# Attention output gain folded into the DVE normalisation, a flat gains tensor, a pairwise w_dn layout, and a later load of the small parameters

A Trainium2 kernel in raw Bass, reviewed for correctness before it was run.

## The reference

~~~python
import math
import jax, jax.numpy as jnp
from jax import lax
import numpy as np
D_MODEL = 1024
BATCH = 1
SEQ = 1024
DEPTH = 1
CHUNK = 64
MIX_WIDTH = D_MODEL
ATTN_WIDTH = MIX_WIDTH // 2
SSM_WIDTH = MIX_WIDTH - ATTN_WIDTH
HEAD_DIM = 64
N_HEADS = ATTN_WIDTH // HEAD_DIM
Q_BLOCK = 128
SSM_GROUP = 16
N_SSM_GROUPS = SSM_WIDTH // SSM_GROUP
SSM_STATE = 64
DT_MIN = 1e-3
DT_MAX = 1e-1
IN_WIDTH = 3 * ATTN_WIDTH + N_HEADS + SSM_WIDTH
N_EXPERTS = 32
TOP_K = 4
D_FF = D_MODEL
SWIGLU_LIMIT = 7.0
SWIGLU_ALPHA = 1.702
MOE_BLOCK = 128
PLE_DIM = 256
NORM_EPS = 1e-5
kernel_name = "hymba_s5_fox_moe_ple_encoder"
def rmsnorm(x, g):
    xf = x.astype(jnp.float32)
    y = xf * lax.rsqrt(jnp.mean(xf * xf, axis=-1, keepdims=True) + NORM_EPS)
    return (y * g.astype(jnp.float32)).astype(x.dtype)
def forgetting_attention(q, k, v, log_f):
    b, s, h, dh = q.shape
    n_blk = s // Q_BLOCK
    c_t = jnp.cumsum(log_f, axis=1).transpose(0, 2, 1)
    c_blocks = c_t.reshape(b, h, n_blk, Q_BLOCK).transpose(2, 0, 1, 3)
    q_blocks = q.reshape(b, n_blk, Q_BLOCK, h, dh).transpose(1, 0, 2, 3, 4)
    key_pos = jnp.arange(s)
    scale = dh ** -0.5
    def one_block(args):
        i, q_i, c_i = args
        q_pos = i * Q_BLOCK + jnp.arange(Q_BLOCK)
        logits = jnp.einsum('bqhd,bkhd->bhqk', q_i, k,
                            preferred_element_type=jnp.float32) * scale
        logits = logits + c_i[..., :, None] - c_t[..., None, :]
        logits = jnp.where(key_pos[None, :] <= q_pos[:, None], logits, -jnp.inf)
        w = jax.nn.softmax(logits, axis=-1)
        return jnp.einsum('bhqk,bkhd->bqhd', w.astype(v.dtype), v)
    out = lax.map(one_block, (jnp.arange(n_blk), q_blocks, c_blocks))
    return out.transpose(1, 0, 2, 3, 4).reshape(b, s, h, dh)
def s5_mixer(u, lam_re, lam_im, log_dt, b_re, b_im, c_re, c_im, d_skip, w_glu, b_glu):
    bsz, s, _ = u.shape
    f32 = jnp.float32
    uf = u.astype(f32).reshape(bsz, s, N_SSM_GROUPS, SSM_GROUP)
    dt = jnp.exp(log_dt.astype(f32))[:, None]
    lr = lam_re.astype(f32)
    li = lam_im.astype(f32)
    mag = jnp.exp(lr * dt)
    ab_re = mag * jnp.cos(li * dt)
    ab_im = mag * jnp.sin(li * dt)
    den = lr * lr + li * li
    nr = ab_re - 1.0
    z_re = (nr * lr + ab_im * li) / den
    z_im = (ab_im * lr - nr * li) / den
    br = b_re.astype(f32)
    bi = b_im.astype(f32)
    bb_re = z_re[..., None] * br - z_im[..., None] * bi
    bb_im = z_re[..., None] * bi + z_im[..., None] * br
    bu_re = jnp.einsum('bsgc,gpc->bsgp', uf, bb_re)
    bu_im = jnp.einsum('bsgc,gpc->bsgp', uf, bb_im)
    a_re = jnp.broadcast_to(ab_re, (1, s) + ab_re.shape)
    a_im = jnp.broadcast_to(ab_im, (1, s) + ab_im.shape)
    def combine(e1, e2):
        a1r, a1i, b1r, b1i = e1
        a2r, a2i, b2r, b2i = e2
        return (a2r * a1r - a2i * a1i,
                a2r * a1i + a2i * a1r,
                a2r * b1r - a2i * b1i + b2r,
                a2r * b1i + a2i * b1r + b2i)
    _, _, x_re, x_im = lax.associative_scan(combine, (a_re, a_im, bu_re, bu_im), axis=1)
    y = (jnp.einsum('bsgp,gcp->bsgc', x_re, c_re.astype(f32))
         - jnp.einsum('bsgp,gcp->bsgc', x_im, c_im.astype(f32)))
    y = y.reshape(bsz, s, SSM_WIDTH) + d_skip.astype(f32) * u.astype(f32)
    g = jax.nn.gelu(y)
    out = g * jax.nn.sigmoid(g @ w_glu.astype(f32) + b_glu.astype(f32))
    return out.astype(u.dtype)
def clamped_swiglu(gu):
    gate = jnp.minimum(gu[:, :D_FF], SWIGLU_LIMIT)
    up = jnp.clip(gu[:, D_FF:], -SWIGLU_LIMIT, SWIGLU_LIMIT)
    return gate * jax.nn.sigmoid(SWIGLU_ALPHA * gate) * (up + 1.0)
def moe_ffn(h, w_router, b_router, w_gu, b_gu, w_dn, b_dn):
    t, d = h.shape
    logits = (h @ w_router + b_router).astype(jnp.float32)
    top_val, top_idx = lax.top_k(logits, TOP_K)
    gates = jax.nn.softmax(top_val, axis=-1)
    n_assign = t * TOP_K
    flat_e = top_idx.reshape(-1)
    flat_tok = jnp.broadcast_to(jnp.arange(t, dtype=jnp.int32)[:, None], (t, TOP_K)).reshape(-1)
    flat_g = gates.reshape(-1)
    order = jnp.argsort(flat_e)
    se = flat_e[order]
    stok = flat_tok[order]
    sg = flat_g[order]
    counts = jnp.bincount(flat_e, length=N_EXPERTS)
    starts = jnp.cumsum(counts) - counts
    padded = (counts + MOE_BLOCK - 1) // MOE_BLOCK * MOE_BLOCK
    pad_end = jnp.cumsum(padded)
    pad_start = pad_end - padded
    dest = pad_start[se] + jnp.arange(n_assign) - starts[se]
    cap = n_assign + N_EXPERTS * MOE_BLOCK
    n_blocks = cap // MOE_BLOCK
    row_tok = jnp.full((cap,), t, dtype=jnp.int32).at[dest].set(stok)
    row_gate = jnp.zeros((cap,), jnp.float32).at[dest].set(sg)
    blk_expert = jnp.minimum(
        jnp.searchsorted(pad_end, jnp.arange(n_blocks) * MOE_BLOCK, side='right'),
        N_EXPERTS - 1)
    h_pad = jnp.concatenate([h, jnp.zeros((1, d), h.dtype)], axis=0)
    def expert_block(args):
        e, toks = args
        xb = h_pad[toks]
        act = clamped_swiglu(xb @ w_gu[e] + b_gu[e])
        return act @ w_dn[e] + b_dn[e]
    y = lax.map(expert_block, (blk_expert, row_tok.reshape(n_blocks, MOE_BLOCK)))
    y = y.reshape(cap, d) * row_gate[:, None].astype(y.dtype)
    return jnp.zeros((t + 1, d), y.dtype).at[row_tok].add(y)[:t]
def setup_inputs(seed: int = 0) -> dict:
    key = jax.random.key(seed)
    ks = jax.random.split(key, 32)
    f32 = jnp.float32
    nrm = lambda k, shape, scale: jax.random.normal(k, shape, f32) * scale
    G, P, C = N_SSM_GROUPS, SSM_STATE, SSM_GROUP
    x = nrm(ks[0], (BATCH, SEQ, D_MODEL), 1.0)
    p = nrm(ks[1], (DEPTH, BATCH, SEQ, PLE_DIM), 1.0)
    norm_mix_g = 1.0 + nrm(ks[2], (DEPTH, D_MODEL), 0.02)
    w_in = nrm(ks[3], (DEPTH, D_MODEL, IN_WIDTH), D_MODEL ** -0.5)
    b_f = jnp.linspace(1.0, 6.0, N_HEADS, dtype=f32)[None, :] + nrm(ks[4], (DEPTH, N_HEADS), 0.1)
    lam_re = -0.5 + nrm(ks[5], (DEPTH, G, P), 0.01)
    lam_im = jnp.broadcast_to(math.pi * jnp.arange(P, dtype=f32), (DEPTH, G, P)) + nrm(ks[6], (DEPTH, G, P), 0.01)
    log_dt = jax.random.uniform(ks[7], (DEPTH, G), f32, math.log(DT_MIN), math.log(DT_MAX))
    b_re = nrm(ks[8], (DEPTH, G, P, C), (2 * C) ** -0.5)
    b_im = nrm(ks[9], (DEPTH, G, P, C), (2 * C) ** -0.5)
    c_re = nrm(ks[10], (DEPTH, G, C, P), (2 * P) ** -0.5)
    c_im = nrm(ks[11], (DEPTH, G, C, P), (2 * P) ** -0.5)
    d_skip = nrm(ks[12], (DEPTH, SSM_WIDTH), 1.0)
    w_glu = nrm(ks[13], (DEPTH, SSM_WIDTH, SSM_WIDTH), SSM_WIDTH ** -0.5)
    b_glu = nrm(ks[14], (DEPTH, SSM_WIDTH), 0.01)
    attn_out_g = 1.0 + nrm(ks[15], (DEPTH, ATTN_WIDTH), 0.02)
    ssm_out_g = 1.0 + nrm(ks[16], (DEPTH, SSM_WIDTH), 0.02)
    w_out = nrm(ks[17], (DEPTH, MIX_WIDTH, D_MODEL), MIX_WIDTH ** -0.5)
    norm_ffn_g = 1.0 + nrm(ks[18], (DEPTH, D_MODEL), 0.02)
    w_router = nrm(ks[19], (DEPTH, D_MODEL, N_EXPERTS), D_MODEL ** -0.5)
    b_router = nrm(ks[20], (DEPTH, N_EXPERTS), 0.01)
    w_gu = nrm(ks[21], (DEPTH, N_EXPERTS, D_MODEL, 2 * D_FF), D_MODEL ** -0.5)
    b_gu = nrm(ks[22], (DEPTH, N_EXPERTS, 2 * D_FF), 0.01)
    w_dn = nrm(ks[23], (DEPTH, N_EXPERTS, D_FF, D_MODEL), D_FF ** -0.5)
    b_dn = nrm(ks[24], (DEPTH, N_EXPERTS, D_MODEL), 0.01)
    norm_ple_g = 1.0 + nrm(ks[25], (DEPTH, D_MODEL), 0.02)
    w_ple_gate = nrm(ks[26], (DEPTH, D_MODEL, D_MODEL), D_MODEL ** -0.5)
    w_ple_proj = nrm(ks[27], (DEPTH, PLE_DIM, D_MODEL), PLE_DIM ** -0.5)
    norm_final_g = 1.0 + nrm(ks[28], (D_MODEL,), 0.02)
    return {"x": x, "p": p, "norm_mix_g": norm_mix_g, "w_in": w_in, "b_f": b_f,
            "lam_re": lam_re, "lam_im": lam_im, "log_dt": log_dt,
            "b_re": b_re, "b_im": b_im, "c_re": c_re, "c_im": c_im,
            "d_skip": d_skip, "w_glu": w_glu, "b_glu": b_glu,
            "attn_out_g": attn_out_g, "ssm_out_g": ssm_out_g, "w_out": w_out,
            "norm_ffn_g": norm_ffn_g, "w_router": w_router, "b_router": b_router,
            "w_gu": w_gu, "b_gu": b_gu, "w_dn": w_dn, "b_dn": b_dn,
            "norm_ple_g": norm_ple_g, "w_ple_gate": w_ple_gate, "w_ple_proj": w_ple_proj,
            "norm_final_g": norm_final_g}
def reference(x, p, norm_mix_g, w_in, b_f, lam_re, lam_im, log_dt, b_re, b_im, c_re, c_im,
              d_skip, w_glu, b_glu, attn_out_g, ssm_out_g, w_out, norm_ffn_g,
              w_router, b_router, w_gu, b_gu, w_dn, b_dn,
              norm_ple_g, w_ple_gate, w_ple_proj, norm_final_g):
    bsz, s, d = x.shape
    split_at = [ATTN_WIDTH, 2 * ATTN_WIDTH, 3 * ATTN_WIDTH, 3 * ATTN_WIDTH + N_HEADS]
    for i in range(DEPTH):
        h = rmsnorm(x, norm_mix_g[i])
        proj = h @ w_in[i]
        q, k, v, f_logit, u = jnp.split(proj, split_at, axis=-1)
        q = q.reshape(bsz, s, N_HEADS, HEAD_DIM)
        k = k.reshape(bsz, s, N_HEADS, HEAD_DIM)
        v = v.reshape(bsz, s, N_HEADS, HEAD_DIM)
        log_f = jax.nn.log_sigmoid(f_logit.astype(jnp.float32) + b_f[i].astype(jnp.float32))
        attn = forgetting_attention(q, k, v, log_f).reshape(bsz, s, ATTN_WIDTH)
        ssm = s5_mixer(u, lam_re[i], lam_im[i], log_dt[i], b_re[i], b_im[i], c_re[i], c_im[i],
                       d_skip[i], w_glu[i], b_glu[i])
        mixed = jnp.concatenate([rmsnorm(attn, attn_out_g[i]), rmsnorm(ssm, ssm_out_g[i])], axis=-1)
        x = x + mixed @ w_out[i]
        h = rmsnorm(x, norm_ffn_g[i]).reshape(bsz * s, d)
        x = x + moe_ffn(h, w_router[i], b_router[i], w_gu[i], b_gu[i], w_dn[i], b_dn[i]).reshape(bsz, s, d)
        gate = jax.nn.sigmoid(rmsnorm(x, norm_ple_g[i]) @ w_ple_gate[i])
        x = x + gate * (p[i] @ w_ple_proj[i])
    return rmsnorm(x, norm_final_g)
_drawn_inputs = setup_inputs
def setup_inputs(seed=0):
    import zlib
    import numpy as np
    out = dict(_drawn_inputs(seed))
    spreads = {}
    factors = {'lam_re': 64.0,
     'b_glu': 6.499,
     'b_gu': 8.0,
     'b_dn': 8.0,
     'norm_ple_g': 50.784,
     'norm_final_g': 7.464,
     'b_re': 2.867,
     'c_im': 2.769}
    for name, (base, spread) in spreads.items():
        noise = np.random.default_rng([zlib.crc32(name.encode()), seed]).standard_normal(out[name].shape)
        drawn = base * np.exp(spread * noise) if base else spread * noise
        out[name] = __import__('jax').numpy.asarray(drawn.astype(out[name].dtype))
    for name, factor in factors.items():
        out[name] = (out[name] * factor).astype(out[name].dtype)
    return out
~~~

## The kernel before

This version passed the check below.

Parts that the change does not touch are left out, as marked.

~~~python
from contextlib import ExitStack
import math
import numpy as np
import concourse.bass as bass
from concourse import mybir
ALU = mybir.AluOpType
ACT = mybir.ActivationFunctionType
F32 = mybir.dt.float32
BF16 = mybir.dt.bfloat16
I32 = mybir.dt.int32
U32 = mybir.dt.uint32
AX_X = mybir.AxisListType.X
P = 128
D = 1024
T = 1024
KT = D // P
HEADS, DH = 8, 64
QT = T // P
CH = 8
NCH = T // CH
SSW = 512
SC = 16
NG = SSW // SC
GP = NG // 2
NB = 4
GB = GP // NB
E = 32
TOPK = 4
W = 256
FT = 8
MAXPASS = E + T * TOPK // W
ROWS = T * TOPK
EPS = 1e-5
WIDTHS = tuple(range(P, W + 1, 8))
FAR = 1e30
O_GMIX, O_GFFN, O_GPLE, O_GATT, O_GSSM, O_BGLU = 0, 8, 16, 24, 28, 32
O_LR, O_LI, O_LDT = 36, 52, 68
O_BR, O_BI, O_CR, O_CI = 84, 340, 596, 852
N_SMALL = 1108
O_ID, O_TRI, O_IOTA, O_PIDX, O_TID, O_MA = 0, 128, 256, 384, 385, 393
N_CONST = 521
PROJ = ([("u", t) for t in range(8)] + [("v", t) for t in range(8)] + [("f", n) for n in range(2)]
        + [("k", m, n) for m in range(4) for n in range(2)] + [("q", m, n) for m in range(4) for n in range(2)])
PIECES = [(k, b) for b in range(NB) for k in ("prep", "state", "out")]
PIECE_AFTER = {}
# ... lines 46 to 51 left out
TILES = [(h, i) for h in range(HEADS) for i in (0, 7, 1, 6, 2, 5, 3, 4)]
LONG = [sum(i >= 4 for _, i in TILES[:s + 1]) for s in range(len(TILES))]
def build(nc, x_cm, x_tm, pT, small, consts, b_f, d_skipT, b_router, gains, w_in, w_glu, w_out,
          w_router, w_gu, w_dn, b_exp, w_ple_gate, w_ple_proj, out, hs, ys):
    with ExitStack() as ctx:
        sem = {}
        def S(name):
            if name not in sem:
                sem[name] = ctx.enter_context(nc.semaphore(name))
            return sem[name]
        base = (nc.sbuf_base + 127) // 128 * 128
        R_Q = base
        R_H = R_Q + 32768
        R_K = R_H + 32768
        R_V = R_K + 32768
        R_PT = R_V + 16640
        R_U = R_PT + 18432
        R_S = R_U + 16384
        R_C = R_S + 48640
# ... lines 71 to 78 left out
        ps = ctx.enter_context(nc.psum_tensor("ps", [P, 8, 512], F32))
# ... lines 80 to 152 left out
        p1 = at("p1", [P, 576], F32, o); o += 2304
        p2 = at("p2", [P, 576], F32, o); o += 2304
        assert o <= R_C
        wglu = at("wglu", [P, 4, 512], F32, R_S)
        gel = at("gel", [P, NG, CH, SC], F32, R_S + 8192)
        gtm = at("gtm", [P, CH, NG, SC], F32, R_S + 24576)
        gT = at("gT", [P, 4, T], F32, R_K)
        ssmT = at("ssmT", [P, 4, T], F32, R_K + 16384)
        sqs = at("sqs", [P, 4, T], F32, R_S + 8192)
        sgl = at("sgl", [P, 2, 512], F32, R_S + 24576)
        osg = at("osg", [P, 2, 512], F32, R_S + 28672)
        gffn = at("gffn", [P, D], F32, R_S + 40960)
        rss = at("rss", [P, 8], F32, R_S + 40960 + 4096)
        wout = at("wout", [P, KT, D], F32, R_V)
        x1 = at("x1", [P, 8, D], F32, R_Q)
        hn = at("hn", [P, 8, D], F32, R_S + 8192)
        h2T = at("h2T", [P, 2, KT, P], F32, R_K)
        wr = at("wr", [P, KT, 32], F32, R_U)
        o = R_U + 1024
        lg = at("lg", [P, 8, 32], F32, o); o += 1024
        m8 = at("m8", [P, 8, 8], F32, o); o += 256
        i8 = at("i8", [P, 8, 8], U32, o); o += 256
        idxf = at("idxf", [P, 8 * TOPK], F32, o); o += 128
        ex4 = at("ex4", [P, 8, TOPK], F32, o); o += 128
        sm4 = at("sm4", [P, 8], F32, o); o += 32
# ... lines 178 to 215 left out
        o = R_U
        yg = at("yg", [P, 2, TOPK, D], F32, o); o += 32768
        xnT = at("xnT", [P, 2, KT, P], F32, o); o += 8192
        ot = at("ot", [P, 2, D], F32, o); o += 8192
        sgp = at("sgp", [P, D], F32, o); o += 4096
        sqj = at("sqj", [P, D], F32, o); o += 4096
        assert o <= R_C
        def v_at(h):
            return min(h * (DH + 1), HEADS * (DH + 1) - P)
        block = ctx.enter_context(nc.Block())
        @block.sync
        def _(sp):
            sp.dma_start(par[:, :], small).then_inc(S("par_ld"), 16)
            for k in range(KT):
                if k == KT // 2:
                    sp.dma_start(w_u[:, :, :], w_in[:, :, 1544:2056]).then_inc(S("wu_ld"), 16)
                sp.dma_start(hT[:, k, :], x_cm[:, k, :]).then_inc(S(f"in_ld{k}"), 16)
            sp.dma_start(w_v[:, :, :], w_in[:, :, 1024:1536]).then_inc(S("wv_ld"), 16)
            sp.dma_start(wf[:, :, :], w_in[:, :, 1536:1544]).then_inc(S("wf_ld"), 16)
            sp.dma_start(w_k[:, :, :], w_in[:, :, 512:1024]).then_inc(S("wk_ld"), 16)
            sp.wait_ge(S("pj_mm"), 8)
            sp.dma_start(w_q[:, :, :], w_in[:, :, 0:512]).then_inc(S("wq_ld"), 16)
            def toeplitz(b):
                sp.wait_ge(S("kd_ready"), b + 1)
                for t in range(CH):
                    sp.dma_start(toep[SC * t:SC * t + SC, :, SC * t:P], ksb[:, :, 0:P - SC * t]).then_inc(S("tp_ld"), 16)
            toeplitz(0)
            toeplitz(1)
            sp.wait_ge(S("cum_ready"), 1)
            sp.wait_ge(S("aug_k"), 1)
            sp.dma_start(kA[65:66, :, :], zf[:, :]).then_inc(S("c_ld"), 16)
            toeplitz(2)
            sp.wait_ge(S("aug_q"), 1)
            sp.dma_start(qA[64:65, :, :], azf[:, :]).then_inc(S("cq_ld"), 16)
            toeplitz(3)
            sp.wait_ge(S("sy_mm"), NB)
            sp.dma_start(wglu[:, :, :], w_glu).then_inc(S("glu_ld"), 16)
            sp.dma_start(gffn[:, :], gains[:, 0, :]).then_inc(S("glu_ld"), 16)
            sp.wait_ge(S("s_mm"), len(TILES))
            sp.dma_start(x1[:, :, :], x_tm).then_inc(S("out_ld"), 16)
            sp.wait_ge(S("pv_mm"), len(TILES))
            sp.dma_start(wout[:, :, :], w_out).then_inc(S("out_ld"), 16)
            sp.wait_ge(S("gt_mm"), 8)
            sp.dma_start(wr[:, :, :], w_router).then_inc(S("out_ld"), 16)
            for t in range(8):
                sp.wait_ge(S("hn_ready"), t + 1)
                sp.dma_start(hs[t * P:t * P + P, :], hn[:, t, :]).then_inc(S("hs_st"), 16)
            sp.wait_ge(S("tab_ready"), 1)
            sp.dma_start(passrow[0:1, :], passtab[0:MAXPASS + 2, :]).then_inc(S("tab_ld"), 16)
            sp.wait_ge(S("tab_ld"), 16)
            npass = sp.value_load(passrow[0:1, 3:4], min_val=T * TOPK // W, max_val=MAXPASS)
            def wait_at(name, value):
                sp.wait_ge(S(name), value)
                sp.sem_inc(S("sp_passed"), 1)
            def table(b):
                e = sp.value_load(passrow[0:1, bass.ds(4 * b, 1)], min_val=0, max_val=E - 1)
                return e
            def gu_chunk(e, f):
                sp.dma_start(wg[:, f], w_gu[bass.ds(e, 1), f].rearrange("o p k g m -> (o p) k g m")).then_inc(S(f"in_ld{f}"), 16)
            def dn_chunk(e, j):
                sp.dma_start(wd[:, 2 * j:2 * j + 2], w_dn[bass.ds(e, 1), 2 * j:2 * j + 2].rearrange("o d p k m -> (o p) d k m")
                             ).then_inc(S(f"dn_ld{j}"), 16)
            sp.wait_ge(S("rt_mm"), 8)
            sp.wait_ge(S("rt_evac"), 8)
            e0 = table(0)
            sp.wait_ge(S("id_mm"), 1)
            for f in range(FT):
                gu_chunk(e0, f)
            for j in range(KT // 2):
                dn_chunk(e0, j)
            with sp.Fori(1, npass) as b:
                e = table(b)
                for f in range(FT):
                    wait_at("gu_mm", b * FT - FT + f + 1)
                    gu_chunk(e, f)
                for j in range(KT // 2):
                    wait_at("dn_mm", b * KT - KT + 2 * j + 2)
                    dn_chunk(e, j)
            wait_at("gu_mm", npass * FT)
            sp.dma_start(wpp[:, :, :], w_ple_proj).then_inc(S("wpp_ld"), 16)
            sp.dma_start(ppT[:, :, :, :], pT).then_inc(S("wpp_ld"), 16)
            sp.dma_start(grow[:, :, :], gains[:, 1:3, :]).then_inc(S("wp_ld"), 16)
            sp.dma_start(wpg[:, :, :], w_ple_gate).then_inc(S("wp_ld"), 16)
            for t in range(8):
                sp.wait_ge(S("o_ready"), t + 1)
                sp.dma_start(out[:, t, :], ot[:, t % 2, :]).then_inc(S(f"o_st{t % 2}"), 16)
            sp.wait_ge(S("o_st0"), 64)
            sp.wait_ge(S("o_st1"), 64)
        @block.gpsimd
        def _(pool):
            g = nc.gpsimd
            chain = [0]
            def link(ins):
                chain[0] += 1
# ... lines 310 to 316 left out
            link(g.memset(toep[:, :, :], 0.0))
            pool.wait_ge(S("par_ld"), 16)
            pool.wait_ge(S("small_ld"), 80)
            cr = par[:, O_CR:O_CR + GP * SC].rearrange("p (g c) -> p g c", c=SC)
# ... lines 321 to 396 left out
            e0 = pool.value_load(passrow[0:1, 0:1], min_val=0, max_val=E - 1)
            pool.dma_start(bin_[:, :], b_exp[bass.ds(e0, 1)].rearrange("o p c -> (o p) c")).then_inc(S("be_ld"), 16)
            pool.sem_inc(S("y_free"), 1)
            def wait_at(name, value):
                pool.wait_ge(S(name), value)
                pool.sem_inc(S("pool_passed"), 1)
            def gather_pass(b, ahead):
                n_then = pool.value_load(passrow[0:1, bass.ds(4 * b + 4 * ahead + 2, 1)], min_val=0, max_val=W)
                wait_at("xp_mm", 2 * b + 2 * ahead)
                wait_at("xp2_mm", 2 * b + 2 * ahead)
                g.tensor_copy(rowc[:, :], rowid[:, bass.ds(2 * b + 2 * ahead, 2)]).then_inc(S("rowc_ready"), 1)
                wait_at("rowc_ready", b + ahead + 1)
                gather(0)
# ... lines 410 to 414 left out
            with pool.Fori(0, npass) as b:
# ... lines 416 to 418 left out
                wait_at("be_used", b + 1)
                pool.dma_start(bin_[:, :], b_exp[bass.ds(e, 1)].rearrange("o p c -> (o p) c")).then_inc(S("be_ld"), 16)
                gather_pass(b, 2)
                wait_at("y_evac", b * KT + KT + 3)
                with pool.If(n > P):
                    pool.dma_start(ys[bass.ds(r0, W), :].rearrange("(a p) d -> p a d", p=P), yb[:, :, :]).then_inc(S("y_st"), 16)
                with pool.Else():
                    pool.dma_start(ys[bass.ds(r0, P), :], yb[:, 0, :]).then_inc(S("y_st"), 16)
                pool.wait_ge(S("y_st"), b * 16 + 16)
                pool.sem_inc(S("y_free"), 1)
# ... lines 429 to 440 left out
        def _(act):
# ... lines 442 to 450 left out
            def piece(kind, b):
                if kind == "prep":
                    act.wait_ge(S("ut_mm"), b + 1)
                    a.activation(ugT[:, :, :], ps[:, 0:2, :].rearrange("p b (s j) -> p (b s) j", j=NCH), ACT.Copy).then_inc(S("ut_evac"), 1)
                    act.wait_ge(S("bt_mm"), b + 1)
                    a.activation(bm_r[:, :, :], ps[:, 6, :].rearrange("p (s j) -> p s j", j=P), ACT.Copy)
                    a.activation(bm_i[:, :, :], ps[:, 7, :].rearrange("p (s j) -> p s j", j=P), ACT.Copy).then_inc(S("bt_evac"), 1)
                    act.wait_ge(S("kk_mm"), b + 1)
                    a.activation(ksb[:, :, :].rearrange("p (g s) j -> p s g j", s=2), ps[0:SC, 0:2, :].rearrange("p s (g j) -> p s g j", j=NCH), ACT.Copy).then_inc(S("k_evac"), 1)
                if kind == "out":
                    act.wait_ge(S("sy_mm"), b + 1)
# ... lines 462 to 465 left out
            def s5_angles():
                act.wait_ge(S("par_ld"), 16)
                act.wait_ge(S("small_ld"), 80)
                a.activation(cf[:, 0, :], par[:, O_LDT:O_LDT + GP], ACT.Exp).then_inc(S("dt_ready"), 1)
                act.wait_ge(S("ang_ready"), 1)
                a.activation(cf[:, 2, :], cf[:, 1, :], ACT.Exp)
# ... lines 472 to 474 left out
            for i, un in enumerate(PROJ):
# ... lines 476 to 479 left out
                if un[0] == "u":
                    a.activation(u[:, :, un[1], :], ps[:, bank, :].rearrange("p (g c) -> p g c", c=SC), ACT.Copy,
                                 scale=rtok[:, un[1]:un[1] + 1]).then_inc(S("pj_evac"), 1)
                    if un[1] == 3:
                        s5_angles()
                elif un[0] == "v":
                    a.activation(vA[:, un[1], :, 0:DH], ps[:, bank, :].rearrange("p (h d) -> p h d", d=DH), ACT.Copy,
                                 scale=rtok[:, 8 + un[1]:9 + un[1]]).then_inc(S("pj_evac"), 1)
                elif un[0] == "f":
                    if un[1] == 0:
                        act.wait_ge(S("rtok_mm"), 1)
                        a.activation(kA[64:66, :, :].rearrange("p h t -> p (h t)"), ones[64:66, 0:1].to_broadcast([2, HEADS * T]),
                                     ACT.Copy).then_inc(S("aug_k"), 1)
                    if un[1] == 1:
                        act.wait_ge(S("lf_in"), 1)
                        a.activation(azf[:, :], azf[:, :], ACT.Exp, scale=-1.0).then_inc(S("act_chain"), 1)
                        act.wait_ge(S("act_chain"), 1)
                        a.activation(azf[:, :], azf[:, :], ACT.Ln, bias=1.0).then_inc(S("lf_out"), 1)
                if un == ("k", 3, 1):
                    act.wait_ge(S("c_ld"), 16)
                    act.wait_ge(S("pj_mm"), i + 1)
                    a.activation(qA[64:66, :, :].rearrange("p h t -> p (h t)"), ones[64:66, 0:1].to_broadcast([2, HEADS * T]),
                                 ACT.Copy).then_inc(S("aug_q"), 1)
                if i in PIECE_AFTER:
                    piece(*PIECE_AFTER[i])
            def exp(s):
# ... lines 506 to 512 left out
                a.activation(probs[:, s % 2, 0:(i + 1) * P], ps[:, slot:slot + 2, :].rearrange("p b n -> p (b n)")[:, 0:(i + 1) * P],
                             ACT.Exp, bias=low[:, s % 4:s % 4 + 1], scale=-1.0).then_inc(S("exp_done"), 1)
            def first_keys(s):
                _, i = TILES[s]
                n = min(i + 1, 4)
                act.wait_ge(S("pa_mm"), s + 1)
                if s >= 2:
                    act.wait_ge(S("pv_mm"), s - 1)
                a.activation(probT[:, s % 2, 0:n, :], ps[:, 4, 0:n * P].rearrange("p (k q) -> p k q", q=P), ACT.Copy).then_inc(S("pa_evac"), 1)
            exp(0)
            exp(1)
            for s in range(len(TILES)):
# ... lines 525 to 527 left out
                if s == len(TILES) // 2:
                    act.wait_ge(S("gel_in"), 1)
                    a.activation(gel[:, :, :, :].rearrange("p g t c -> p (g t c)"), gel[:, :, :, :].rearrange("p g t c -> p (g t c)"), ACT.Tanh, scale=math.sqrt(2 / math.pi)).then_inc(S("gel_th"), 1)
            for t in range(8):
                act.wait_ge(S("gt_mm"), t + 1)
                a.activation(gT[:, :, t * P:t * P + P], ps[:, t % 4, :].rearrange("p (c j) -> p c j", c=4), ACT.Copy).then_inc(S("gt_evac"), 1)
            act.wait_ge(S("pv_evac"), len(TILES))
            for i in range(QT):
                a.activation(attnT[:, i // 2, 512 * (i % 2):512 * (i % 2) + 512], attn[:, i, :], ACT.Square, accum_out=ssum[:, i:i + 1]).then_inc(S("as_ready"), 1)
            act.wait_ge(S("am_ready"), 1)
            a.activation(ssum[:, :], ssum[:, :], ACT.Sqrt).then_inc(S("ad_ready"), 1)
            for n in range(8):
                co, hf = n // 2, n % 2
                act.wait_ge(S("gl_mm"), n + 1)
                a.activation(sgl[:, n % 2, :], ps[:, 4 + n % 2, :], ACT.Sigmoid, bias=par[:, O_BGLU + co:O_BGLU + co + 1]).then_inc(S("gl_sig"), 1)
                act.wait_ge(S("gl_out"), n + 1)
                a.activation(sqs[:, co, hf * 512:hf * 512 + 512], osg[:, n % 2, :], ACT.Square)
                a.activation(ssmT[:, co, hf * 512:hf * 512 + 512], osg[:, n % 2, :], ACT.Copy,
                             scale=par[:, O_GSSM + co:O_GSSM + co + 1]).then_inc(S("ssm_ready"), 1)
            for i in range(QT):
                act.wait_ge(S("at_mm"), i + 1)
                for c in range(4):
                    ins = a.activation(attnT[:, c, i * P:i * P + P], ps[:, i % 4, c * P:c * P + P], ACT.Copy,
                                       scale=par[:, O_GATT + c:O_GATT + c + 1])
                ins.then_inc(S("at_evac"), 1)
            act.wait_ge(S("sm_ready"), 1)
            a.activation(rss[:, :], rss[:, :], ACT.Sqrt).then_inc(S("sd2_ready"), 1)
            def ffn_norm(t):
                act.wait_ge(S("x1_ready"), t + 1)
                a.activation(hn[:, t, :], x1[:, t, :], ACT.Square, accum_out=ssum[:, t:t + 1]).then_inc(S("row_sq"), 1)
                act.wait_ge(S("row_ms"), t + 1)
                a.activation(ssum[:, t:t + 1], ssum[:, t:t + 1], ACT.Sqrt).then_inc(S("row_sd"), 1)
            def router_in(t):
                act.wait_ge(S("ht_mm"), t + 1)
                a.activation(h2T[:, t % 2, :, :].rearrange("p k j -> p (k j)"), ps[:, 4:6, :].rearrange("p b n -> p (b n)"),
                             ACT.Copy).then_inc(S("ht_evac"), 1)
            for t in range(8):
                ffn_norm(t)
# ... lines 566 to 570 left out
            def xt_half(a_, turned, done, count):
                for j in range(2):
                    act.wait_ge(S(turned), count + j + 1)
                    a.activation(xT[:, 4 * j:4 * j + 4, a_ * P:a_ * P + P], ps[:, 6 - 2 * a_ + j, :].rearrange("p (k q) -> p k q", q=P),
                                 ACT.Copy).then_inc(S(done), 1)
            def xt_rows(n, count):
                xt_half(0, "xp_mm", "xt_evac", count)
# ... lines 578 to 582 left out
            def y_out(d, count):
                act.wait_ge(S("yt_mm"), count)
                a.activation(yb[:, :, d * P:d * P + P], ps[:, 4 + d % 2, 0:W].rearrange("p (a d) -> p a d", a=2),
                             ACT.Copy).then_inc(S("y_evac"), 1)
            act.wait_ge(S("hs_st"), 16 * 8)
            xt_rows(act.value_load(passrow[0:1, 2:3], min_val=0, max_val=W), 0)
            act.sem_inc(S("y_evac"), 2)
            with act.Fori(0, npass) as b:
                n_next = act.value_load(passrow[0:1, bass.ds(4 * b + 6, 1)], min_val=0, max_val=W)
                for f in range(FT):
                    act.wait_ge(S("g_ready"), b * FT + f + 1)
                    a.activation(sg[:, f % 2, :], gb[:, f % 2, :], ACT.Sigmoid, scale=1.702).then_inc(S("sig_ready"), 1)
                    if f == 0:
                        y_out(KT - 1, b * KT + 2)
# ... lines 597 to 606 left out
            def gate_in(t):
                act.wait_ge(S("nt_mm"), t + 1)
                a.activation(xnT[:, t % 2, :, :].rearrange("p k j -> p (k j)"), ps[:, 0:2, :].rearrange("p b n -> p (b n)"),
                             ACT.Copy).then_inc(S("nt_evac"), 1)
            def ple_gate(t, n):
                act.wait_ge(S("pg_mm"), 2 * t + n + 1)
# ... lines 613 to 615 left out
            def fin_norm(t):
                act.wait_ge(S("x3_half"), 2 * t + 2)
                a.activation(sqj[:, :], x1[:, t, :], ACT.Square, accum_out=rstd[:, t:t + 1]).then_inc(S("zs_ready"), 1)
                act.wait_ge(S("zm_ready"), t + 1)
                a.activation(rstd[:, t:t + 1], rstd[:, t:t + 1], ACT.Sqrt).then_inc(S("zd_ready"), 1)
            for i in range(16):
                act.wait_ge(S("pp_mm"), i + 1)
                a.activation(ple_in[:, i // 2, 512 * (i % 2):512 * (i % 2) + 512], ps[:, 4 + i % 4, :], ACT.Copy).then_inc(S("pp_evac"), 1)
            ple_norm(0)
            gate_in(0)
# ... lines 626 to 635 left out
        def _(dve):
# ... lines 637 to 645 left out
            C = lambda i: cf[:, i, :]
# ... lines 647 to 748 left out
            def batch_scan(b):
# ... lines 750 to 768 left out
                v.tensor_tensor(xs_r[:, :, 1:NCH], v_r[:, :, 0:NCH - 1], v_i[:, :, 0:NCH - 1], ALU.subtract).then_inc(S("xr_ready"), 1)
            dve.wait_ge(S("par_ld"), 16)
            for k in range(KT):
                dve.wait_ge(S("sq_ready"), k + 1)
                v.tensor_scalar(hT[:, k, :], hT[:, k, :], par[:, O_GMIX + k:O_GMIX + k + 1], None, ALU.mult).then_inc(S("h_ready"), 1)
            dve.wait_ge(S("sq_mm"), KT)
            for n in range(2):
# ... lines 776 to 781 left out
            link(v.reciprocal(rbh[:, :], rbh[:, :]))
            dve.wait_ge(S("par_ld"), 16)
            dve.wait_ge(S("small_ld"), 80)
            v.tensor_copy(ident_b[:, :], ident)
            dve.wait_ge(S("par_ld"), 16)
            dve.wait_ge(S("small_ld"), 80)
            link(v.tensor_copy(mask_qk[:, :], mask_f[:, :]))
# ... lines 789 to 791 left out
            for i, un in enumerate(PROJ):
                bank = 2 + i % 4
                if un[0] == "f":
                    if un[1] == 0:
                        dve.wait_ge(S("par_ld"), 16)
                        dve.wait_ge(S("small_ld"), 80)
                        dve.wait_ge(S("pj_mm"), i)
# ... lines 799 to 801 left out
                    link(v.tensor_tensor(zh, ps[0:8, bank, :], rbh[64 * un[1]:64 * un[1] + 8, :], ALU.mult))
                    v.tensor_scalar(zh, zh, bf[:, 0:1], None, ALU.add).then_inc(S("pj_evac"), 1)
                    if un[1] == 1:
                        dve.wait_ge(S("pj_evac"), i + 1)
# ... lines 806 to 808 left out
                        link(v.tensor_tensor_scan(zf[:, :], one8[:, :], azf[:, :], 0.0, ALU.mult, ALU.add))
                        v.tensor_scalar(azf[:, :], zf[:, :], -1.0, None, ALU.mult).then_inc(S("cum_ready"), 1)
                if un[0] in "kq":
                    dst = kA if un[0] == "k" else qA
# ... lines 813 to 843 left out
            def head_out(s):
# ... lines 845 to 849 left out
                    dve.wait_ge(S("pv_evac"), s - 1)
                link(v.reciprocal(rden[:, s % 2:s % 2 + 1], acc[:, DH:DH + 1]))
                v.tensor_scalar(attn[:, i, DH * h:DH * h + DH], acc[:, 0:DH], rden[:, s % 2:s % 2 + 1], None, ALU.mult).then_inc(S("pv_evac"), 1)
            row_low(0)
            row_low(1)
            for s in range(len(TILES)):
                if s + 2 < len(TILES):
                    row_low(s + 2)
                last_keys(s)
                if s >= 1:
                    head_out(s - 1)
            head_out(len(TILES) - 1)
            dve.wait_ge(S("as_ready"), QT)
            v.tensor_scalar(ssum[:, :], ssum[:, :], 1.0 / 512, EPS, ALU.mult, ALU.add).then_inc(S("am_ready"), 1)
            dve.wait_ge(S("ad_ready"), 1)
            link(v.reciprocal(rstd[:, :], ssum[:, :]))
            for i in range(QT):
                v.tensor_scalar(attn[:, i, :], attn[:, i, :], rstd[:, i:i + 1], None, ALU.mult).then_inc(S("an_ready"), 1)
            def add_squares(n):
                co, hf = n // 2, n % 2
                dve.wait_ge(S("ssm_ready"), n + 1)
                if n >= 4:
                    dve.wait_ge(S("sqs_ready"), n - 3)
                half = sqs[:, 0, hf * 512:hf * 512 + 512]
                v.tensor_tensor(half, half, sqs[:, co, hf * 512:hf * 512 + 512], ALU.add).then_inc(S("sqs_ready"), 1)
            for n in range(8):
                co, hf = n // 2, n % 2
                dve.wait_ge(S("gl_sig"), n + 1)
                if n >= 2:
                    dve.wait_ge(S("ssm_ready"), n - 1)
# ... lines 880 to 893 left out
            def norm_rows(t):
# ... lines 895 to 899 left out
                link(v.reciprocal(rstd[:, t:t + 1], ssum[:, t:t + 1]))
                v.scalar_tensor_tensor(hn[:, t, :], x1[:, t, :], rstd[:, t:t + 1], gffn[:, :], ALU.mult, ALU.mult).then_inc(S("hn_ready"), 1)
            def logits(t):
                dve.wait_ge(S("rt_mm"), t + 1)
                link(v.tensor_tensor(lg[:, t, :], ps[:, 6 + t % 2, 0:32], brt[:, :], ALU.add))
                link(v.max(m8[:, t, :], lg[:, t, :]))
                v.max_index(i8[:, t, :], m8[:, t, :], lg[:, t, :]).then_inc(S("rt_evac"), 1)
                dve.wait_ge(S("rt_evac"), t + 1)
                ix = idxf[:, TOPK * t:TOPK * t + TOPK]
                link(v.tensor_copy(ix, i8[:, t, 0:TOPK]))
                link(v.tensor_tensor(oh[:, t, :, :], ix.unsqueeze(2).to_broadcast([P, TOPK, 32]),
                                     iota32.unsqueeze(1).to_broadcast([P, TOPK, 32]), ALU.is_equal))
                v.tensor_reduce(sel[:, t, :], oh[:, t, :, :].rearrange("p k e -> p e k"), AX_X, ALU.add).then_inc(S("sel_ready"), 1)
            dve.wait_ge(S("out_ld"), 48)
            dve.wait_ge(S("glu_ld"), 32)
            dve.wait_ge(S("par_ld"), 16)
            dve.wait_ge(S("small_ld"), 80)
            dve.wait_ge(S("gt_mm"), 8)
            for t in range(8):
                resid(t, 0)
                resid(t, 1)
                norm_rows(t)
                if t >= 1:
                    logits(t - 1)
            logits(7)
            v.tensor_tensor(ex4[:, :, :], m8[:, :, 0:TOPK], m8[:, :, 0:1].to_broadcast([P, 8, TOPK]), ALU.subtract).then_inc(S("top_ready"), 1)
            dve.wait_ge(S("sel_ready"), 8)
            dve.wait_ge(S("cnt_mm"), 1)
            R = lambda i: rt[:, i, :]
# ... lines 929 to 988 left out
            with dve.Fori(0, npass) as b:
                dve.wait_ge(S("be_ld"), b * 16 + 16)
                dve.wait_ge(S("yt_evac"), b * KT + 2)
                v.tensor_copy(bcur[:, 0:24], bin_[:, :])
                v.tensor_scalar(bcur[:, 24:32], bin_[:, 8:16], 1.0, None, ALU.add).then_inc(S("be_used"), 1)
                dve.wait_ge(S("be_used"), b + 1)
                def glu_out(f):
                    dve.wait_ge(S("sig_ready"), b * FT + f + 1)
                    v.tensor_tensor(tb[:, f % 2, :], gb[:, f % 2, :], sg[:, f % 2, :], ALU.mult).then_inc(S("tb_ready"), 1)
                    dve.wait_ge(S("tb_ready"), b * FT + f + 1)
                    v.scalar_tensor_tensor(actT[:, f, :], ub[:, f % 2, :], -6.0, tb[:, f % 2, :],
                                           ALU.max, ALU.mult).then_inc(S("act_ready"), 1)
                for f in range(FT):
                    dve.wait_ge(S("gu_mm"), b * FT + f + 1)
                    if f >= 2:
                        dve.wait_ge(S("act_ready"), b * FT + f - 1)
                    v.tensor_scalar(gb[:, f % 2, :], ps[:, f % 2, 0:W], bcur[:, f:f + 1], 7.0, ALU.add, ALU.min).then_inc(S("g_ready"), 1)
                    v.tensor_scalar(ub[:, f % 2, :], ps[:, f % 2, W:2 * W], bcur[:, 24 + f:25 + f], 8.0, ALU.add, ALU.min).then_inc(S("gu_evac"), 1)
                    dve.wait_ge(S("gu_evac"), b * FT + f + 3)
                    glu_out(f)
                for d in range(KT):
                    dve.wait_ge(S("dn_mm"), b * KT + d + 1)
                    dve.wait_ge(S("yt_mm"), b * KT + d + 1)
                    v.tensor_scalar(yT[:, d % 2, :], ps[:, 2 + d % 2, 0:W], bcur[:, 16 + d:17 + d], None, ALU.add).then_inc(S("yt_evac"), 1)
            def combine(t):
                dve.wait_ge(S(f"yg_ld{t % 2}"), 16 * TOPK * (t // 2 + 1))
# ... lines 1015 to 1025 left out
                if t >= 2:
                    dve.wait_ge(S("nt_mm"), t - 1)
                v.scalar_tensor_tensor(xn[:, t % 2, :], x1[:, t, :], ssum[:, t:t + 1], grow[:, 0, :], ALU.mult, ALU.mult).then_inc(S("xn_ready"), 1)
            def finish(t):
                for n in range(2):
# ... lines 1031 to 1034 left out
                dve.wait_ge(S("zs_ready"), t + 1)
                v.tensor_scalar(rstd[:, t:t + 1], rstd[:, t:t + 1], 1.0 / D, EPS, ALU.mult, ALU.add).then_inc(S("zm_ready"), 1)
                dve.wait_ge(S("zd_ready"), t + 1)
                link(v.reciprocal(rstd[:, t:t + 1], rstd[:, t:t + 1]))
# ... lines 1039 to 1050 left out
        def _(pe):
# ... lines 1052 to 1205 left out
                if s >= 1:
                    values(s - 1)
            values(len(TILES) - 1)
            pe.wait_ge(S("gel_out"), 1)
            pe.wait_ge(S("exp_done"), len(TILES))
            for t in range(8):
                if t >= 4:
                    pe.wait_ge(S("gt_evac"), t - 3)
                for c in range(4):
                    ins = m.transpose(ps[:, t % 4, c * P:c * P + P], gtm[:, t, 8 * c:8 * c + 8, :].rearrange("p g c -> p (g c)"), ident)
                ins.then_inc(S("gt_mm"), 1)
            pe.wait_ge(S("gt_evac"), 8)
            pe.wait_ge(S("glu_ld"), 32)
            pe.wait_ge(S("pv_evac"), len(TILES))
            for n in range(8):
                co, hf = n // 2, n % 2
                if n >= 2:
                    pe.wait_ge(S("gl_sig"), n - 1)
                for k in range(4):
                    ins = m.matmul(ps[:, 4 + n % 2, :], wglu[:, k, co * P:co * P + P], gT[:, k, hf * 512:hf * 512 + 512],
                                   start=(k == 0), stop=(k == 3))
                ins.then_inc(S("gl_mm"), 1)
            for i in range(QT):
                pe.wait_ge(S("an_ready"), i + 1)
                if i >= 4:
                    pe.wait_ge(S("at_evac"), i - 3)
                for c in range(4):
                    ins = m.transpose(ps[:, i % 4, c * P:c * P + P], attn[:, i, c * P:c * P + P], ident)
# ... lines 1234 to 1256 left out
            def route(t):
# ... lines 1258 to 1262 left out
                ins.then_inc(S("rt_mm"), 1)
            pe.wait_ge(S("at_evac"), QT)
            pe.wait_ge(S("out_ld"), 48)
            pe.wait_ge(S("sm_ready"), 1)
# ... lines 1267 to 1330 left out
            with pe.Fori(0, npass) as b:
                pe.wait_ge(S("xt_evac"), b * 2 + 2)
                pe.wait_ge(S("xt2_evac"), b * 2 + 2)
                def gate_up(w):
                    for f in range(FT):
                        pe.wait_ge(S(f"in_ld{f}"), b * 16 + 32)
                        pe.wait_ge(S("gu_evac"), b * FT + f + 1)
                        for g_ in range(2):
                            for k in range(KT):
# ... lines 1340 to 1349 left out
                def down(w):
                    for d in range(KT):
# ... lines 1352 to 1354 left out
                        for f in range(FT):
                            if d == 0:
                                pe.wait_ge(S("act_ready"), b * FT + f + 1)
                            ins = m.matmul(ps[:, 2 + d % 2, 0:w], wd[:, d, f, :], actT[:, f, 0:w], start=(f == 0), stop=(f == FT - 1))
                        ins.then_inc(S("dn_mm"), 1)
# ... lines 1360 to 1381 left out
            def gate(t, n):
# ... lines 1383 to 1388 left out
                ins.then_inc(S("pg_mm"), 1)
            pe.wait_ge(S("wp_ld"), 32)
            turn_tail(0)
            for t in range(8):
# ... lines 1393 to 1406 left out
def kernel(x, p, norm_mix_g, w_in, b_f, lam_re, lam_im, log_dt, b_re, b_im, c_re, c_im, d_skip, w_glu, b_glu,
# ... lines 1408 to 1411 left out
    A = np.asarray
# ... lines 1413 to 1416 left out
        a = A(a)
        return cont(a.reshape(-1, P, a.shape[-1]).transpose(1, 0, 2))
    def pairs(a):
        a = A(a)
        a = a.reshape((GP, 2, 64) + a.shape[2:])
        return np.moveaxis(a, 0, 2).reshape(P, -1)
    small = np.concatenate([
        col(norm_mix_g[0]), col(norm_ffn_g[0]), col(norm_ple_g[0]), col(attn_out_g[0]), col(ssm_out_g[0]), col(b_glu[0]),
        pairs(lam_re[0]), pairs(lam_im[0]), pairs(np.broadcast_to(A(log_dt[0])[:, None], (NG, 64))),
        pairs(b_re[0]), pairs(b_im[0]), pairs(A(c_re[0]).transpose(0, 2, 1)), pairs(A(c_im[0]).transpose(0, 2, 1))], axis=1)
    x2 = A(x).reshape(T, D)
    gu = A(w_gu).reshape(E, KT, P, 2, FT, P).transpose(0, 4, 2, 1, 3, 5)
    dn = A(w_dn).reshape(E, FT, P, KT, P).transpose(0, 3, 2, 1, 4)
    bgu = A(b_gu).reshape(E, 16, P).transpose(0, 2, 1)
    bdn = A(b_dn).reshape(E, 8, P).transpose(0, 2, 1)
    ple = A(p).reshape(NCH, CH, 2, P).transpose(3, 2, 1, 0)
    ins = {
        "x_cm": kmaj(x2.T), "x_tm": x2.reshape(P, 8, D), "pT": ple, "small": small, "consts": shape_constants(),
        "b_f": A(b_f).reshape(8, 1), "d_skipT": A(d_skip).reshape(NG, SC).T,
        "b_router": np.broadcast_to(A(b_router).reshape(1, E), (P, E)),
        "gains": np.broadcast_to(np.stack([A(norm_ffn_g[0]), A(norm_ple_g[0]), A(norm_final_g)]), (P, 3, D)),
        "w_in": kmaj(w_in[0]), "w_glu": kmaj(w_glu[0]), "w_out": kmaj(w_out[0]), "w_router": kmaj(w_router[0]),
        "w_gu": gu, "w_dn": dn, "b_exp": np.concatenate([bgu, bdn], axis=2),
        "w_ple_gate": kmaj(w_ple_gate[0]), "w_ple_proj": kmaj(w_ple_proj[0]),
    }
    nc = bacc.Bacc("TRN2", target_bir_lowering=False, num_devices=1)
    arrays, aps = {}, []
    for name, a in ins.items():
        arrays[f"in_{name}"] = cont(a)
        aps.append(nc.dram_tensor(f"in_{name}", a.shape, mybir.dt.from_np(a.dtype), kind="ExternalInput").ap())
    out = nc.dram_tensor("out", (P, 8, D), F32, kind="ExternalOutput").ap()
    hs = nc.dram_tensor("normalised_rows", (T, D), F32).ap()
    ys = nc.dram_tensor("expert_rows", (ROWS + W, D), F32).ap()
# ... lines 1450 to 1453 left out
~~~

## The change

The change trims work around the attention output and the weight loads. The attention output gain is loaded as a broadcast row `gatt` and multiplied in by the DVE with the row normalisation, so that ACT evacuates each transposed block with one copy instead of four scaled copies. `w_dn` is laid out on the host so that each two-column-block chunk is one contiguous run per partition. The small parameter table is loaded after the first two input slices, so that the first squares can start earlier.

~~~diff
--- before.py
+++ after.py
@@ -161,8 +161,9 @@
         sqs = at("sqs", [P, 4, T], F32, R_S + 8192)
         sgl = at("sgl", [P, 2, 512], F32, R_S + 24576)
         osg = at("osg", [P, 2, 512], F32, R_S + 28672)
         gffn = at("gffn", [P, D], F32, R_S + 40960)
+        gatt = at("gatt", [P, 512], F32, R_S + 45312)
         rss = at("rss", [P, 8], F32, R_S + 40960 + 4096)
         wout = at("wout", [P, KT, D], F32, R_V)
         x1 = at("x1", [P, 8, D], F32, R_Q)
         hn = at("hn", [P, 8, D], F32, R_S + 8192)
@@ -224,10 +225,11 @@
             return min(h * (DH + 1), HEADS * (DH + 1) - P)
         block = ctx.enter_context(nc.Block())
         @block.sync
         def _(sp):
-            sp.dma_start(par[:, :], small).then_inc(S("par_ld"), 16)
             for k in range(KT):
+                if k == 2:
+                    sp.dma_start(par[:, :], small).then_inc(S("par_ld"), 16)
                 if k == KT // 2:
                     sp.dma_start(w_u[:, :, :], w_in[:, :, 1544:2056]).then_inc(S("wu_ld"), 16)
                 sp.dma_start(hT[:, k, :], x_cm[:, k, :]).then_inc(S(f"in_ld{k}"), 16)
             sp.dma_start(w_v[:, :, :], w_in[:, :, 1024:1536]).then_inc(S("wv_ld"), 16)
@@ -249,9 +251,10 @@
             sp.dma_start(qA[64:65, :, :], azf[:, :]).then_inc(S("cq_ld"), 16)
             toeplitz(3)
             sp.wait_ge(S("sy_mm"), NB)
             sp.dma_start(wglu[:, :, :], w_glu).then_inc(S("glu_ld"), 16)
-            sp.dma_start(gffn[:, :], gains[:, 0, :]).then_inc(S("glu_ld"), 16)
+            sp.dma_start(gffn[:, :], gains[:, 0:D]).then_inc(S("glu_ld"), 16)
+            sp.dma_start(gatt[:, :], gains[:, 3 * D:3 * D + 512]).then_inc(S("glu_ld"), 16)
             sp.wait_ge(S("s_mm"), len(TILES))
             sp.dma_start(x1[:, :, :], x_tm).then_inc(S("out_ld"), 16)
             sp.wait_ge(S("pv_mm"), len(TILES))
             sp.dma_start(wout[:, :, :], w_out).then_inc(S("out_ld"), 16)
@@ -272,9 +275,9 @@
                 return e
             def gu_chunk(e, f):
                 sp.dma_start(wg[:, f], w_gu[bass.ds(e, 1), f].rearrange("o p k g m -> (o p) k g m")).then_inc(S(f"in_ld{f}"), 16)
             def dn_chunk(e, j):
-                sp.dma_start(wd[:, 2 * j:2 * j + 2], w_dn[bass.ds(e, 1), 2 * j:2 * j + 2].rearrange("o d p k m -> (o p) d k m")
+                sp.dma_start(wd[:, 2 * j:2 * j + 2], w_dn[bass.ds(e, 1), j].rearrange("o p d k m -> (o p) d k m")
                              ).then_inc(S(f"dn_ld{j}"), 16)
             sp.wait_ge(S("rt_mm"), 8)
             sp.wait_ge(S("rt_evac"), 8)
             e0 = table(0)
@@ -293,9 +296,9 @@
                     dn_chunk(e, j)
             wait_at("gu_mm", npass * FT)
             sp.dma_start(wpp[:, :, :], w_ple_proj).then_inc(S("wpp_ld"), 16)
             sp.dma_start(ppT[:, :, :, :], pT).then_inc(S("wpp_ld"), 16)
-            sp.dma_start(grow[:, :, :], gains[:, 1:3, :]).then_inc(S("wp_ld"), 16)
+            sp.dma_start(grow[:, :, :], gains[:, D:3 * D].rearrange("p (a d) -> p a d", a=2)).then_inc(S("wp_ld"), 16)
             sp.dma_start(wpg[:, :, :], w_ple_gate).then_inc(S("wp_ld"), 16)
             for t in range(8):
                 sp.wait_ge(S("o_ready"), t + 1)
                 sp.dma_start(out[:, t, :], ot[:, t % 2, :]).then_inc(S(f"o_st{t % 2}"), 16)
@@ -545,12 +548,9 @@
                 a.activation(ssmT[:, co, hf * 512:hf * 512 + 512], osg[:, n % 2, :], ACT.Copy,
                              scale=par[:, O_GSSM + co:O_GSSM + co + 1]).then_inc(S("ssm_ready"), 1)
             for i in range(QT):
                 act.wait_ge(S("at_mm"), i + 1)
-                for c in range(4):
-                    ins = a.activation(attnT[:, c, i * P:i * P + P], ps[:, i % 4, c * P:c * P + P], ACT.Copy,
-                                       scale=par[:, O_GATT + c:O_GATT + c + 1])
-                ins.then_inc(S("at_evac"), 1)
+                a.activation(attnT[:, :, i * P:i * P + P], ps[:, i % 4, :].rearrange("p (c j) -> p c j", c=4), ACT.Copy).then_inc(S("at_evac"), 1)
             act.wait_ge(S("sm_ready"), 1)
             a.activation(rss[:, :], rss[:, :], ACT.Sqrt).then_inc(S("sd2_ready"), 1)
             def ffn_norm(t):
                 act.wait_ge(S("x1_ready"), t + 1)
@@ -858,14 +858,15 @@
                 last_keys(s)
                 if s >= 1:
                     head_out(s - 1)
             head_out(len(TILES) - 1)
+            dve.wait_ge(S("glu_ld"), 48)
             dve.wait_ge(S("as_ready"), QT)
             v.tensor_scalar(ssum[:, :], ssum[:, :], 1.0 / 512, EPS, ALU.mult, ALU.add).then_inc(S("am_ready"), 1)
             dve.wait_ge(S("ad_ready"), 1)
             link(v.reciprocal(rstd[:, :], ssum[:, :]))
             for i in range(QT):
-                v.tensor_scalar(attn[:, i, :], attn[:, i, :], rstd[:, i:i + 1], None, ALU.mult).then_inc(S("an_ready"), 1)
+                v.scalar_tensor_tensor(attn[:, i, :], attn[:, i, :], rstd[:, i:i + 1], gatt[:, :], ALU.mult, ALU.mult).then_inc(S("an_ready"), 1)
             def add_squares(n):
                 co, hf = n // 2, n % 2
                 dve.wait_ge(S("ssm_ready"), n + 1)
                 if n >= 4:
@@ -910,9 +911,9 @@
                 link(v.tensor_tensor(oh[:, t, :, :], ix.unsqueeze(2).to_broadcast([P, TOPK, 32]),
                                      iota32.unsqueeze(1).to_broadcast([P, TOPK, 32]), ALU.is_equal))
                 v.tensor_reduce(sel[:, t, :], oh[:, t, :, :].rearrange("p k e -> p e k"), AX_X, ALU.add).then_inc(S("sel_ready"), 1)
             dve.wait_ge(S("out_ld"), 48)
-            dve.wait_ge(S("glu_ld"), 32)
+            dve.wait_ge(S("glu_ld"), 48)
             dve.wait_ge(S("par_ld"), 16)
             dve.wait_ge(S("small_ld"), 80)
             dve.wait_ge(S("gt_mm"), 8)
             for t in range(8):
@@ -1214,9 +1215,9 @@
                 for c in range(4):
                     ins = m.transpose(ps[:, t % 4, c * P:c * P + P], gtm[:, t, 8 * c:8 * c + 8, :].rearrange("p g c -> p (g c)"), ident)
                 ins.then_inc(S("gt_mm"), 1)
             pe.wait_ge(S("gt_evac"), 8)
-            pe.wait_ge(S("glu_ld"), 32)
+            pe.wait_ge(S("glu_ld"), 48)
             pe.wait_ge(S("pv_evac"), len(TILES))
             for n in range(8):
                 co, hf = n // 2, n % 2
                 if n >= 2:
@@ -1425,17 +1426,17 @@
         pairs(lam_re[0]), pairs(lam_im[0]), pairs(np.broadcast_to(A(log_dt[0])[:, None], (NG, 64))),
         pairs(b_re[0]), pairs(b_im[0]), pairs(A(c_re[0]).transpose(0, 2, 1)), pairs(A(c_im[0]).transpose(0, 2, 1))], axis=1)
     x2 = A(x).reshape(T, D)
     gu = A(w_gu).reshape(E, KT, P, 2, FT, P).transpose(0, 4, 2, 1, 3, 5)
-    dn = A(w_dn).reshape(E, FT, P, KT, P).transpose(0, 3, 2, 1, 4)
+    dn = A(w_dn).reshape(E, FT, P, KT // 2, 2, P).transpose(0, 3, 2, 4, 1, 5)
     bgu = A(b_gu).reshape(E, 16, P).transpose(0, 2, 1)
     bdn = A(b_dn).reshape(E, 8, P).transpose(0, 2, 1)
     ple = A(p).reshape(NCH, CH, 2, P).transpose(3, 2, 1, 0)
     ins = {
         "x_cm": kmaj(x2.T), "x_tm": x2.reshape(P, 8, D), "pT": ple, "small": small, "consts": shape_constants(),
         "b_f": A(b_f).reshape(8, 1), "d_skipT": A(d_skip).reshape(NG, SC).T,
         "b_router": np.broadcast_to(A(b_router).reshape(1, E), (P, E)),
-        "gains": np.broadcast_to(np.stack([A(norm_ffn_g[0]), A(norm_ple_g[0]), A(norm_final_g)]), (P, 3, D)),
+        "gains": np.broadcast_to(np.concatenate([A(norm_ffn_g[0]), A(norm_ple_g[0]), A(norm_final_g), A(attn_out_g[0])]), (P, 3 * D + 512)),
         "w_in": kmaj(w_in[0]), "w_glu": kmaj(w_glu[0]), "w_out": kmaj(w_out[0]), "w_router": kmaj(w_router[0]),
         "w_gu": gu, "w_dn": dn, "b_exp": np.concatenate([bgu, bdn], axis=2),
         "w_ple_gate": kmaj(w_ple_gate[0]), "w_ple_proj": kmaj(w_ple_proj[0]),
     }
~~~

## The check

The check is the build for the chip, then a run in the instruction-level simulator with its race detector on. The run must end, and the outputs must be finite and agree with the reference within bounds. The ways it can end:

A. it passes
B. a data race: two accesses to the same memory (SBUF, PSUM or DRAM) that nothing orders, a PSUM bank conflict among them
C. a semaphore race: a wait that different increments can meet, or an increment or clear that is not ordered with a wait and can change what the wait sees
D. deadlock or hang: instructions wait on each other for ever, whether the build finds the cycle, the simulator stops, or the run times out
E. NaN or inf turns up in an output or on the way
F. wrong values: finite, but they differ from the reference by more than the check allows
G. a read of memory that was never written or still holds another tile's data, or an access out of bounds
H. the build refuses the kernel: no space, an operand or instruction that the hardware rules do not allow, or a check of the builder such as low-precision accumulation
I. the chip stops the program with an error

## The review, before the run

**`gatt` placement (least trust).** `gatt` covers R_S+45312 to R_S+47360. `gffn` ends at 45056, `rss` at 45088, and R_C is R_S+48640, so it fits and overlaps neither. `wglu`, `gel`, `gtm`, `sqs`, `sgl`, `osg` and `hn` all end at or below 40960.

The earlier tenants are S5 buffers, probably `p1` and `p2`, which close that chain of allocations before `assert o <= R_C`. The load follows `sp.wait_ge(S("sy_mm"), NB)`, the wait that already protects `wglu` and `gffn` over the same region. S5 scratch feeds coefficients that the PE consumes before the last `sy_mm`, so its reads are ordered before the DMA. The remaining risk is a buffer in the omitted layout that outlives S5 in those 2 KiB.

Any later tenants appear only after residual and router work. That work needs `at_evac`, hence all eight `an_ready`, hence every read of `gatt`.

**`glu_ld` counts.** There are now three DMAs, 3 × 16 = 48. The DVE waits for 48 before normalising attention and again before `resid`; the PE waits for 48 before the GLU. No visible wait uses a partial count, so completion order among the DMAs does not matter. No other visible engine reads `wglu`, `gffn` or `gatt`.

**Deadlock.** The new DVE wait comes after all `head_out` calls. SP issues the three loads after `sy_mm` reaches NB and before it waits for `s_mm`, so nothing SP needs lies behind the DVE wait. No cycle.

**`par` moved.** It is issued after `hT` slices 0 and 1. Visible consumers wait on `par_ld` itself: the DVE before the first `O_GMIX` multiply, ACT in `s5_angles`, and Pool before `cr`. None relies on `in_ld0`.

**DVE arithmetic.** `scalar_tensor_tensor(attn, attn, rstd, gatt, mult, mult)` has the form already used in `norm_rows`. All operands start at partition 0. `attn` columns are `DH * h + d`, the order of `attn_out_g`. The gain used to be applied after the transpose at feature c·128+p, which is the same element, so the products are the same. The RMS squares are taken before the gain, ordered by `as_ready`.

**ACT evacuation.** The source is one bank, 512 fp32, viewed as [P, 4, 128]. The destination `attnT[:, :, i * P:i * P + P]` is [P, 4, 128] if `attnT` has four planes, as its uses and the siblings `gT` and `ssmT` suggest. The form matches the `gT` evacuation. There is still one `at_evac` per i, total 8, and the PE still waits `i - 3` for a four-bank rotation. The junk squares in `attnT` precede these writes through `as_ready`, `am_ready`, `an_ready` and `at_mm`.

**`gains`.** The host tensor is (128, 3584). Slices 0:1024, 1024:3072 and 3072:3584 give `gffn`, `grow` as [P, 2, 1024] with PLE then final, and `gatt`. The order matches the concatenation.

**`w_dn`.** The reshape gives [e, f, p, j, d, m]; the transpose (0,3,2,4,1,5) gives [e, j, p, d, f, m]. `w_dn[bass.ds(e, 1), j]` is [1, P, 2, 8, 128], and the rearrange matches `wd[:, 2j:2j+2]`. Output block 2j+d and the indexing in `wd[:, d, f, :]` are unchanged. The dynamic slice plus integer index is the form `w_gu` already uses. `dn_ld` increments are unchanged.

**Uninitialised reads, NaN.** The DMA fills all of `gatt` before the DVE reads it. No new divisions or functions appear.

Chances: A 0.87, B 0.05, C 0.01, D 0.01, E 0.01, F 0.02, G 0.01, H 0.02, I 0.00.
Forecast: A.

## The result

The version passed the check.

## Which parts matter

Each of these was run through the same check:

- the change without its part at lines 253 to 276 (from `sp.dma_start(gffn[:, :], gains[:, 0, :]).then_inc(S("glu_ld"), 16)`) of the kernel before: was refused by the build ("IndexError: too many indices for AP: access pattern is 2-dimensional, but 3 were indexed /   line 1450, in kernel: build(nc, *aps, out, hs, ys) /   line 227, in build: @block.sync")
- the change without its part at lines 297 to 552 (from `sp.dma_start(grow[:, :, :], gains[:, 1:3, :]).then_inc(S("wp_ld"), 16)`) of the kernel before: was refused by the build ("IndexError: too many indices for AP: access pattern is 2-dimensional, but 3 were indexed /   line 1454, in kernel: build(nc, *aps, out, hs, ys) /   line 227, in build: @block.sync")

## Why

The version passed, so the ordering and the arithmetic held in the simulator with the race detector on. The lines below say why.

**Placement of `gatt`.** It covers R_S+45312 to R_S+47360. `gffn` ends at R_S+45056, `rss` at R_S+45088, and the region ends at R_S+48640. `hn` ends at R_S+40960, as does `gtm`. No neighbour with a printed offset overlaps.

The earlier S5 tenants are partly left out. The load stands behind `sp.wait_ge(S("sy_mm"), NB)`, the wait that already guarded `wglu` and `gffn`. The pass shows no race was found there. A smaller offset, such as one inside `gffn`, would have let the two loads overwrite each other (not run).

**`glu_ld`.** Three loads now add 3 × 16 = 48. The DVE waits for 48 before normalising and again before `resid`, and the PE waits for 48 before the GLU matmuls. Before the change, two loads made 32 the full count.

Had a wait stayed at 32, it would have become a partial count. The Trainium skill's "DMA: Bandwidth & Descriptors" says that DMAs finish independently and that an intermediate value does not tell which bytes have landed. `wglu` could then have been read early (not run).

**No deadlock.** In SP's code the three loads come after the `sy_mm` wait and before the `s_mm` wait. The new DVE wait comes after the last `head_out`. No printed line makes the loads depend on work behind that wait.

**The gain is applied once.** The DVE now computes `attn[:, i, :], rstd[:, i:i + 1], gatt[:, :], ALU.mult, ALU.mult`, and the ACT copy lost its `scale`. The old gain for block c, partition p is the new gain for column c·128+p, and `attn` columns are `DH * h + d`. Keeping both would have squared the gain and given finite wrong values (not run). The squares for the row mean are taken before the gain, since the DVE waits for `as_ready` to reach `QT` first.

**Evacuation.** One copy moves a whole bank, 512 values seen as 4 × 128, and raises `at_evac` once per `i`. The total stays 8, so the PE's `i - 3` and `QT` waits still fit.

**`w_dn`.** The host array is now [e, j, p, d, f, m]. `w_dn[bass.ds(e, 1), j]` leaves [1, 128, 2, 8, 128], which the rearrange maps to `wd[:, 2 * j:2 * j + 2]`. Splitting the eight output blocks as 2 × 4 with the axis roles exchanged would have permuted them (not run).

**`par`.** Its load moved behind two slices of `hT`, but the printed readers on the DVE, ACT and Pool wait for `par_ld` itself.

**What the runs decide.** Both runs with a part left out stop at build with "IndexError: too many indices for AP: access pattern is 2-dimensional, but 3 were indexed". The old `gains[:, 0, :]` or `gains[:, 1:3, :]` met the flat host tensor. They show that neither old slice can stay once the host tensor is flat.

Each left-out part also held other edits: the `gatt` load and `dn_chunk` in the first, the ACT evacuation in the second. The build stopped before those could be judged. The counts, the placement and the `w_dn` layout therefore rest on code reading and on the one pass.

## On a chip

Nothing shown ran on a chip, so results and timing there are open. The Trainium skill's "VectorE: DVE Perf Modes" describes a hang between two Vector instructions, the first of which has two SBUF tensor inputs starting in different quadrants; `attn` and `gatt` are both indexed over all partitions, so the new DVE instruction is not such a first one.

## The review in hindsight

The forecast was right. The deciding steps were the count "3 × 16 = 48" with both kinds of waiter raised to it, the byte ranges around `gatt`, and the index trace of `w_dn` from host reshape to `wd`.

One step was weaker than its wording. "S5 scratch feeds coefficients that the PE consumes before the last `sy_mm`, so its reads are ordered before the DMA" rests on lines that are left out. The review did mark the remaining risk there and kept 0.05 on B.

It hedged on the shape of `attnT`, saying its uses "suggest" four planes. The printed index `i // 2` with `QT` = 8 shows at least four, and the old loop over `c` fits the same number, though the allocation itself is not printed.

The review checked that all three slices of `gains` fit the flat tensor. The two left-out runs confirm, for the `gffn` and `grow` slices, that this agreement is needed for the build.

## What to carry to other kernels

When a host tensor changes rank, find every slice of it on every queue: in both runs with a part left out, one stale three-index slice was enough for the build to refuse the kernel. When a DMA is added to a shared semaphore, check every wait on it again: a wait that meant all the loads needs the new full count, since the Trainium skill's "DMA: Bandwidth & Descriptors" says that an intermediate value does not tell which bytes have landed. A run that stops at the first build error says nothing about the other edits in the same part.
